# A change to a kernel

A Trainium2 kernel in Tile. Each change is traced through the code before it is run; then its result is given, and at the end why.

## The inputs

From the reference program:

~~~python
D_MODEL = 1024
BATCH = 1
SEQ = 512
DEPTH = 2
N_A_LAYERS = DEPTH // 2
N_B_LAYERS = DEPTH - N_A_LAYERS
CONV_WIDTH = 3
D_FF = 2816
N_HEADS = 8
QK_NOPE_DIM = 128
QK_ROPE_DIM = 64
V_HEAD_DIM = 128
Q_LORA_RANK = 512
KV_LORA_RANK = 256
ROPE_THETA = 10000.0
RMS_EPS = 1e-6
Q_BLOCK = 128
kernel_name = "yoco_shortconv_mla_convffn_trunk"
_drawn_inputs = setup_inputs
def setup_inputs(seed: int = 0) -> dict:
    key = jax.random.key(seed)
    ks = jax.random.split(key, 24)
    f32 = jnp.float32
    def w(k, shape, fan_in):
        return jax.random.normal(k, shape, f32) * (fan_in ** -0.5)
    def gain(k, shape):
        return 1.0 + 0.02 * jax.random.normal(k, shape, f32)
    return {
        "x": jax.random.normal(ks[0], (BATCH, SEQ, D_MODEL), f32),
        "a_mix_norm": gain(ks[1], (N_A_LAYERS, D_MODEL)),
        "a_w_in": w(ks[2], (N_A_LAYERS, D_MODEL, 3 * D_MODEL), D_MODEL),
        "a_conv": w(ks[3], (N_A_LAYERS, CONV_WIDTH, D_MODEL), CONV_WIDTH),
        "a_w_out": w(ks[4], (N_A_LAYERS, D_MODEL, D_MODEL), D_MODEL),
        "b_mix_norm": gain(ks[5], (N_B_LAYERS, D_MODEL)),
        "b_w_dq": w(ks[6], (N_B_LAYERS, D_MODEL, Q_LORA_RANK), D_MODEL),
        "b_q_norm": gain(ks[7], (N_B_LAYERS, Q_LORA_RANK)),
        "b_w_uq": w(ks[8], (N_B_LAYERS, Q_LORA_RANK, N_HEADS * (QK_NOPE_DIM + QK_ROPE_DIM)), Q_LORA_RANK),
        "b_w_o": w(ks[9], (N_B_LAYERS, N_HEADS * V_HEAD_DIM, D_MODEL), N_HEADS * V_HEAD_DIM),
        "kv_in_norm": gain(ks[10], (D_MODEL,)),
        "w_dkv": w(ks[11], (D_MODEL, KV_LORA_RANK + QK_ROPE_DIM), D_MODEL),
        "kv_norm": gain(ks[12], (KV_LORA_RANK,)),
        "w_ukv": w(ks[13], (KV_LORA_RANK, N_HEADS * (QK_NOPE_DIM + V_HEAD_DIM)), KV_LORA_RANK),
        "ffn_norm": gain(ks[14], (DEPTH, D_MODEL)),
        "ffn_w_up": w(ks[15], (DEPTH, D_MODEL, 2 * D_FF), D_MODEL),
        "ffn_conv": w(ks[16], (DEPTH, CONV_WIDTH, 2 * D_FF), CONV_WIDTH),
        "ffn_w_down": w(ks[17], (DEPTH, D_FF, D_MODEL), D_FF),
        "final_norm": gain(ks[18], (D_MODEL,)),
    }
def setup_inputs(seed=0):
    import zlib
    import numpy as np
    out = dict(_drawn_inputs(seed))
    spreads = {}
    factors = {'b_mix_norm': 8.0,
     'b_q_norm': 8.0,
     'kv_in_norm': 8.0,
     'kv_norm': 8.0,
     'ffn_norm': 3.442,
     'final_norm': 2.9}
    for name, (base, spread) in spreads.items():
        noise = np.random.default_rng([zlib.crc32(name.encode()), seed]).standard_normal(out[name].shape)
        drawn = base * np.exp(spread * noise) if base else spread * noise
        out[name] = __import__('jax').numpy.asarray(drawn.astype(out[name].dtype))
    for name, factor in factors.items():
        out[name] = (out[name] * factor).astype(out[name].dtype)
    return out
~~~

## The kernel

This version passes the check below. Parts that the changes do not touch are left out, as marked.

~~~python
from contextlib import ExitStack
import numpy as np
import concourse.bass as bass
import concourse.tile as tile
from concourse import mybir
from concourse.masks import make_identity
from concourse._compat import with_exitstack
F32 = mybir.dt.float32
F32R = mybir.dt.float32r
AF = mybir.ActivationFunctionType
ALU = mybir.AluOpType
AX = mybir.AxisListType
P = 128
T = 512
D = 1024
# ... lines 16 to 24 stand in the diff
CB = 8
NEG = -3.0e38
G_MIX, G_FFN, G_KV, G_B, G_Q, G_C = 0, 8, 24, 32, 40, 44
C_A = 46
C_F = C_A + 24
NV = C_F + 2 * 3 * 2 * NFF
ORDER = [("v", 0), ("v", 1), ("r", 0), ("p", 0), ("r", 1), ("p", 1)]
for _h in range(NH):
    ORDER += [("s", _h)] + ([("a", _h - 1)] if _h else [])
    if _h < 6:
        ORDER += [("p", _h + 2)]
    elif _h == 6:
        ORDER += [("w", 1, 4, 8)]
    else:
        ORDER += [("w", 2, 4, 6)]
    ORDER += [("t", _h)]
# ... lines 41 to 89 stand in the diff
    ident = cp.tile([P, P], F32, name="ident")
    make_identity(nc, ident)
    ones_f = cp.tile([P, P], F32, name="ones_f")
    nc.gpsimd.memset(ones_f, 1.0)
    ones = cp.tile([P, P], F32R, name="ones")
    V.tensor_copy(ones, ones_f)
    S.activation(ones_f, ones_f, AF.Copy)
    def col(c):
        return pv[:, c:c + 1]
    def mm3(ps, w, a, start, stop):
        (wh, wl), (ah, al) = w, a
# ... lines 101 to 108 stand in the diff
                mid()
            mm3(ps, W.take(), a, i == 0, i == n - 1)
        return ps
    def pair(pool, tag, bufs):
        return (pool.tile([P, T], F32R, tag=tag + "H", name=nm(tag + "H"), bufs=bufs),
                pool.tile([P, T], F32R, tag=tag + "L", name=nm(tag + "L"), bufs=bufs))
    def split(pool, tag, bufs, src, gain=None):
        hi, lo = pair(pool, tag, bufs)
        if gain is None:
            S.activation(hi, src, AF.Copy)
            V.tensor_tensor(lo, src, hi, op=ALU.subtract)
        else:
            S.activation(hi, src, AF.Copy, scale=gain)
            V.scalar_tensor_tensor(lo, src, gain, hi, op0=ALU.mult, op1=ALU.subtract)
        return hi, lo
    class Norm:
        def __init__(self):
            self.acc = ap_.tile([P, T], F32, tag="acc", name=nm("acc"), bufs=1)
            self.n = 0
        def add(self, src):
            if self.n == 0:
                S.activation(self.acc, src, AF.Square)
            else:
                sq = ap_.tile([P, T], F32, tag="sq", name=nm("sq"), bufs=2)
                S.activation(sq, src, AF.Square)
                V.tensor_tensor(self.acc, self.acc, sq, op=ALU.add)
            self.n += 1
        def sums(self):
            hi, lo = (ap_.tile([P, T], F32R, tag="sq", name=nm("na"), bufs=2) for _ in range(2))
            S.activation(hi, self.acc, AF.Copy)
            V.tensor_tensor(lo, self.acc, hi, op=ALU.subtract)
            ps = bank()
            PE.matmul(ps, ones, hi, start=True, stop=False)
            PE.matmul(ps, ones, lo, start=False, stop=True)
            c = ap_.tile([P, 16], F32, tag="nc", name=nm("nc"), bufs=2)
            d = ap_.tile([P, T], F32, tag="sq", name=nm("nd"), bufs=2)
            for b in range(4):
                bs = slice(b * P, b * P + P)
                V.tensor_tensor_reduce(out=d[:, bs], in0=ps[:, bs], in1=ident, scale=1.0, scalar=0.0,
                                       op0=ALU.mult, op1=ALU.add, accum_out=c[:, b:b + 1])
            v, t, r, e = (c[:, 4 * i:4 * i + 4] for i in range(4))
            V.tensor_scalar(v, v, 1.0 / (self.n * P), EPS, op0=ALU.mult, op1=ALU.add)
            S.activation(t, v, AF.Sqrt)
            V.reciprocal(r, t)
            V.tensor_tensor(t, v, r, op=ALU.mult)
            V.tensor_tensor(t, t, r, op=ALU.mult)
            V.tensor_scalar(t, t, -0.5, 1.5, op0=ALU.mult, op1=ALU.add)
            V.tensor_tensor(r, r, t, op=ALU.mult)
            rh = ap_.tile([P, 4], F32R, tag="nh", name=nm("nh"), bufs=2)
            S.activation(rh, r, AF.Copy)
            V.tensor_tensor(e, r, rh, op=ALU.subtract)
            self.d, self.r = [], ap_.tile([P, T], F32, tag="rstd", name=nm("rstd"), bufs=2)
            for x in (rh.bitcast(F32), e):
                d = ap_.tile([P, T], F32R, tag="sq", name=nm("nd"), bufs=2)
                for b in range(4):
                    V.tensor_scalar(d[:, b * P:b * P + P], ident, x[:, b:b + 1], None, op0=ALU.mult)
                self.d.append(d)
        def spread(self):
            ps = bank()
            for i, d in enumerate(self.d):
                PE.matmul(ps, ones, d, start=i == 0, stop=i == 1)
            S.activation(self.r, ps, AF.Copy)
    def conv(pool, tag, src, c, step, bufs=2):
        o = pool.tile([P, T], F32, tag=tag, name=nm(tag), bufs=bufs)
        S.activation(o, src, AF.Copy, scale=col(c + 2 * step))
        V.scalar_tensor_tensor(o[:, 1:], src[:, :T - 1], col(c + step), o[:, 1:], op0=ALU.mult, op1=ALU.add)
        V.scalar_tensor_tensor(o[:, 2:], src[:, :T - 2], col(c), o[:, 2:], op0=ALU.mult, op1=ALU.add)
        return o
    def scaled(pool, tag, ps, r, bufs=2):
# ... lines 178 to 209 stand in the diff
            nc.sync.dma_start(t, xT[len(h)])
# ... lines 211 to 285 stand in the diff
        nc.sync.dma_start(mask, tabs[2])
        nc.sync.dma_start(ct, tabs[0:2].rearrange("n p t -> p n t"))
        nc.sync.dma_start(sg, sign)
        cos, sin = (ct[:, i, :] for i in range(2))
        pd = [bank() for _ in range(3)]
        hb = []
# ... lines 292 to 298 stand in the diff
                norm.spread()
                rstd = norm.r
        hg = hb
        cn, norm = [], Norm()
# ... lines 303 to 306 left out
        ks = at.tile([P, T], F32, tag="tm", name="ks", bufs=5)
# ... lines 308 to 326 left out
        vs, kro = {}, []
        def values(half):
            wv = [W.take(4) for _ in range(2)]
            for tb in range(4):
                ps = bank()
                for k in range(2):
                    (wh, wl), (ch, cl) = wv[k], ckv[k]
                    ts_ = slice(tb * P, tb * P + P)
# ... lines 335 to 341 stand in the diff
                G.tensor_tensor(kr, kr, cos, op=ALU.mult)
                G.tensor_tensor(ks, ks, sin, op=ALU.mult)
                V.scalar_tensor_tensor(kr, ks, sg, kr, op0=ALU.mult, op1=ALU.add)
                kro.extend(split(at, "kr", 1, kr))
        qr = []
        def rope(half):
            pa, pb = gemm(ql), gemm(ql, None if half else normq.spread)
            a, b = (scaled(at, "tm", ps, normq.r, 5) for ps in (pa, pb))
            t, u = (at.tile([P, T], F32, tag="tm", name=nm("rp"), bufs=5) for _ in range(2))
            G.tensor_tensor(u, b, sin, op=ALU.mult)
            V.tensor_tensor(t, a, cos, op=ALU.mult)
            V.tensor_tensor(a, a, sin, op=ALU.mult)
# ... lines 354 to 360 stand in the diff
                    nc.sync.dma_start(q[32 * r:32 * r + 32, :].bitcast(F32), s[32 * i:32 * i + 32, :].bitcast(F32))
                qr.append(q)
        qk, es, pts, os_, sums = {}, {}, {}, {}, {}
        def project(hd):
            pk, pq = gemm(ckv), gemm(ql)
# ... lines 366 to 368 left out
        def scores(hd):
            kn, qn = qk.pop(hd)
# ... lines 371 to 388 left out
        def turn(hd):
            pts[hd] = pt = [at.tile([P, 1664], F32R, tag=f"pt{i}", name=nm("pt"), bufs=1) for i in range(2)]
            for i in range(4):
# ... lines 392 to 395 left out
                src = tp[:, :n].rearrange("p (j c) -> p j c", c=P)
# ... lines 397 to 399 left out
        def attend(hd):
            ps, pt = bank(), pts.pop(hd)
            for j in range(4):
                vh, vl = (x[:, (hd % 4) * P:(hd % 4) * P + P] for x in vs[j, hd // 4])
                ph, pl = (x[:, 512 * j:384 * j + 512] for x in pt)
                o = ps[:, j * P:]
# ... lines 406 to 427 stand in the diff
                for k in range(4):
                    PE.transpose(tp[tb][:, k * P:k * P + P], h[4 * half + k][:, tb * P:tb * P + P], ident)
            for tb in range(4):
                r[tb, half] = ap_.tile([P, T], F32, tag="h", name=nm("r"), bufs=KD)
# ... lines 432 to 567 stand in the diff
    parts = [c(i["a_mix_norm"][0]), c(i["ffn_norm"][0]), c(i["ffn_norm"][1]), c(i["kv_in_norm"]),
             c(i["b_mix_norm"][0]), c(i["b_q_norm"][0]), c(i["kv_norm"]), c(i["a_conv"][0]),
             c(i["ffn_conv"][0]), c(i["ffn_conv"][1])]
    return np.ascontiguousarray(np.concatenate(parts, axis=1))
def _tables():
# ... lines 573 to 578 left out
    return np.stack([np.tile(c, (4, 1)), np.tile(s, (4, 1)), mask]).astype(f)
def kernel(**inputs):
# ... lines 581 to 592 left out
    args = [nc.dram_tensor(k, a.shape, F32, kind="ExternalInput").ap() for k, a in arrays.items()]
    args.append(nc.dram_tensor("out", (T, D), F32, kind="ExternalOutput").ap())
# ... lines 595 to 598 left out
~~~

## The check

Each version is built for the chip and then run in the instruction-level simulator with its race detector on. The run must end, and the outputs must be finite and agree with the reference within bounds. A version can fail by a data race, a semaphore race, a deadlock, NaN or inf, wrong values, a read of memory that it has not written, or a refusal by the build. The simulator fills memory that was never written with NaN and refuses most reads of bytes that still belong to an earlier tile. Tile gives a tile its slot at its first write; tiles of one tag take their slots in the order in which the code first writes them, while other ready work may be reordered; a deadlock over slots is found when the kernel is built.

## Change 1, to the kernel above

~~~diff
--- before.py
+++ after.py
@@ -16,9 +16,12 @@
 KD = D // P
 DFF = 2816
 NFF = DFF // P
-SPLIT = 11
-AHEAD = 2
-POOL = range(106, 122, 2)
+FFN = [("p", 0), ("p", 1), ("p", 2), ("p", 3), ("Q", 4), ("Q", 6), ("D", 0, 0, 2), ("p", 8), ("Q", 9), ("Q", 11),
+       ("p", 13), ("Q", 14), ("D", 1, 0, 2), ("Q", 16), ("p", 18), ("Q", 19), ("D", 2, 0, 1), ("p", 21),
+       ("D", 2, 1, 2), ("D", 3, 0, 2)]
+PARTS = [(0, 6), (6, 14), (14, 18), (18, 22)]
+HID = 8
+POOL = {"W11", "W12", "S1", "W22", "S3"}
 NH = 8
 EPS = 1e-6
 SCALE = 192 ** -0.5
@@ -41,49 +44,185 @@
     ORDER += {3: [("w", 0, 0, 4)], 4: [("w", 0, 4, 8)], 5: [("w", 1, 0, 4)], 6: [("w", 2, 0, 4)],
               7: [("w", 2, 6, 8)]}.get(_h, [])
 ORDER += [("a", 7), ("w", 3, 0, 8)]
+def slots():
+    out, open_ = [], None
+    for what, *a in FFN:
+        if what == "Q":
+            out.append(("P1", a[0]))
+            if open_ is not None:
+                out += [("P4", open_), ("P3", open_), ("P6", a[0]), ("P2", a[0]), ("P5", a[0]), ("P7", a[0])]
+            else:
+                out += [("P2", a[0]), ("P6", a[0]), ("P5", a[0]), ("P7", a[0])]
+            open_ = a[0]
+        else:
+            out.append((what, *a))
+            if open_ is not None:
+                out += [("P4", open_), ("P3", open_)]
+                open_ = None
+    return out
+PROD = {"P1": ("W11", "B", True, 0), "P2": ("W12", "A", True, 2), "P6": ("S2", "B", False, 6),
+        "P5": ("S1", "C", True, 4), "P7": ("S3", "B", False, 5), "P4": ("W22", "B", False, 7),
+        "P3": ("S4", "C", False, 3)}
+class Plan:
+    def __init__(self):
+        self.kinds, self.loads, self.part = [], [], []
+    def plain(self, blocks):
+        for b in blocks:
+            self.part.append(b)
+            if len(self.part) == CB:
+                self.kinds.append("plain")
+                self.loads.append(self.part)
+                self.part = []
+    def cols(self, name, m, ks):
+        self.plain((name, k, m) for k in ks)
+    def prod(self, p, name, j):
+        assert not self.part
+        kind = PROD[p][0]
+        self.kinds.append(kind)
+        def raw(row, half):
+            return [(name, 2 * i + half, row * NFF + j + s) for s in range(2) for i in range(KD // 2)]
+        for k, row, half in (("W11", 0, 0), ("W11", 1, 0), ("W11", 1, 1), ("W12", 0, 1)):
+            if k == kind:
+                self.loads.append(raw(row, half))
+def plan():
+    p = Plan()
+    for k in range(KD):
+        for t in (1, 2, 0):
+            p.cols("win", t * KD, [k])
+    for m in range(1, KD):
+        for t in (1, 2, 0):
+            p.cols("win", t * KD + m, range(KD))
+    for m in range(KD):
+        p.cols("wout", m, range(KD))
+    def ffn(layer):
+        for what, j, *h in slots():
+            if what == "p":
+                p.cols(f"up{layer}", j, range(KD))
+                p.cols(f"up{layer}", NFF + j, range(KD))
+            elif what == "D":
+                for half in range(*h):
+                    if layer == 0:
+                        for m in range(4 * half, 4 * half + 4):
+                            p.cols("dn0", m, range(*PARTS[j]))
+                    else:
+                        for k in range(*PARTS[j]):
+                            p.plain(("dn1", k, 4 * half + c) for c in range(4))
+            else:
+                p.prod(what, f"up{layer}", j)
+    ffn(0)
+    for k in range(KD):
+        p.plain(("wd", k, m) for m in range(3))
+    for m in range(4):
+        p.cols("wq", m, range(KD))
+    for what, n, *ms in ORDER:
+        if what == "v":
+            for k in range(2):
+                p.plain(("wv", k, m) for m in range(4 * n, 4 * n + 4))
+        elif what == "r":
+            for m in range(2):
+                p.cols("rope", 2 * n + m, range(4))
+        elif what == "p":
+            p.cols("wk", n, range(2))
+            p.cols("qn", n, range(4))
+        elif what == "w":
+            for m in range(*ms):
+                p.cols("wo", m, (2 * n, 2 * n + 1))
+    ffn(1)
+    assert not p.part
+    return p
 class Weights:
     def __init__(self, nc, pool, src, prefetch):
         self.nc, self.pool, self.src = nc, pool, src
-        self.n = src.shape[0]
-        self.raw, self.ready, self.pos, self.prefetch = [], [], 0, prefetch
-    def load(self, a=0, z=CB):
+        self.kinds = plan().kinds
+        self.n = len(self.kinds)
+        self.raw, self.ready, self.done, self.pos, self.prefetch = 0, [], 0, 0, prefetch
+        self.first, self.group, self.extra = [], {}, None
+    def tile(self, tag, d, pool=None, bufs=3):
+        return (pool or self.pool).tile([P, CB * P], d, tag=tag, name=f"{tag}{self.raw}_{len(self.ready)}", bufs=bufs)
+    def load(self, t, a=0, z=CB):
+        s = slice(a * P, z * P)
+        self.nc.sync.dma_start(t[:, s], self.src[self.raw][:, s])
+        if z == CB:
+            self.raw += 1
+        return t
+    def raw_tile(self):
+        return self.tile("wraw", F32)
+    def spare(self):
+        return self.tile("xr", F32, self.extra, 5)
+    def split(self, raw, a=0, z=CB, engine=None):
         if a == 0:
-            c = len(self.raw)
-            self.raw.append([self.pool.tile([P, CB * P], d, tag=t, name=f"{t}{c}", bufs=3)
-                             for t, d in (("wraw", F32), ("whi", F32R), ("wlo", F32R))])
-        s = slice(a * P, z * P)
-        self.nc.sync.dma_start(self.raw[-1][0][:, s], self.src[len(self.raw) - 1][:, s])
-    def split(self, a=0, z=CB):
-        if a == 0:
-            self.ready.append(self.raw[len(self.ready)])
-        raw, hi, lo = (t[:, a * P:z * P] for t in self.ready[-1])
+            self.ready.append((self.tile("whi", F32R), self.tile("wlo", F32R)))
+        hi, lo = (t[:, a * P:z * P] for t in self.ready[-1])
+        raw = raw[:, a * P:z * P]
         self.nc.scalar.activation(hi, raw, AF.Copy)
-        e = self.nc.gpsimd if len(self.ready) in POOL else self.nc.vector
-        e.tensor_tensor(lo, raw, hi, op=ALU.subtract)
+        (engine or self.nc.vector).tensor_tensor(lo, raw, hi, op=ALU.subtract)
+    def prepare(self):
+        c = len(self.ready)
+        kind, g, V, G = self.kinds[c], self.group, self.nc.vector, self.nc.gpsimd
+        e = G if kind in POOL or c in POOL else V
+        if kind == "plain":
+            raw = self.first.pop(0) if self.first else self.load(self.raw_tile())
+        elif kind == "W11":
+            raw = g["11"] = self.load(self.raw_tile())
+            for n in ("21", "22"):
+                g[n] = self.load(self.spare())
+        elif kind == "S2":
+            g["s3"], g["s2"] = self.spare(), self.spare()
+            V.tensor_tensor(g["s3"], g["11"], g["21"], op=ALU.add)
+            V.tensor_tensor(g["s2"], g["s3"], g["22"], op=ALU.add)
+            raw = g["s2"]
+        elif kind == "W12":
+            raw = g["12"] = self.load(self.spare())
+        elif kind == "S1":
+            raw = g["21"]
+            self.sum(raw, g["22"])
+        elif kind == "S3":
+            raw = g["s3"]
+        elif kind == "W22":
+            raw = g["22"]
+        else:
+            raw = g["s2"]
+            self.sum(raw, g["12"])
+        self.split(raw, engine=e)
+    def sum(self, a, b):
+        self.nc.vector.tensor_tensor(a, a, b, op=ALU.add)
+    def ahead(self):
+        while len(self.ready) < min(self.n, self.done + 1 + self.prefetch):
+            self.prepare()
     def take(self, n=1):
-        c, o = divmod(self.pos, CB)
-        assert o + n <= CB
-        while len(self.ready) < min(self.n, c + 1 + self.prefetch):
-            if len(self.raw) == len(self.ready):
-                self.load()
-            self.split()
+        o = self.pos
+        assert o + n <= CB and self.kinds[self.done] == "plain"
+        self.ahead()
+        hi, lo = self.ready[self.done]
         self.pos += n
-        raw, hi, lo = self.ready[c]
+        if self.pos == CB:
+            self.pos, self.done = 0, self.done + 1
         return hi[:, o * P:(o + n) * P], lo[:, o * P:(o + n) * P]
+    def chunk(self, kind):
+        assert self.pos == 0 and self.kinds[self.done] == kind
+        self.ahead()
+        self.done += 1
+        return self.ready[self.done - 1]
 @with_exitstack
 def trunk(ctx: ExitStack, tc: tile.TileContext, xT, wst, pvec, tabs, sign, gfin, out):
     nc = tc.nc
     V, S, G, PE = nc.vector, nc.scalar, nc.gpsimd, nc.tensor
-    cp = ctx.enter_context(tc.tile_pool(name="cp", bufs=1))
-    wp = ctx.enter_context(tc.tile_pool(name="wp", bufs=1))
-    ap_ = ctx.enter_context(tc.tile_pool(name="ap", bufs=1))
-    pp = ctx.enter_context(tc.tile_pool(name="pp", bufs=8, space=bass.MemoryType.PSUM))
+    def open_(name, side):
+        p = tc.tile_pool(name=name, bufs=1, side=side, reuse_waits="tile")
+        return p, p.__enter__()
+    def close(p):
+        p[0].__exit__(None, None, None)
+    cp = ctx.enter_context(tc.tile_pool(name="cp", bufs=1, side="left"))
+    wp = ctx.enter_context(tc.tile_pool(name="wp", bufs=1, side="left"))
+    ap_ = ctx.enter_context(tc.tile_pool(name="ap", bufs=1, side="left"))
+    pp = ctx.enter_context(tc.tile_pool(name="pp", bufs=4, space=bass.MemoryType.PSUM))
     uid = [0]
     def nm(s):
         uid[0] += 1
         return f"{s}_{uid[0]}"
-    def bank():
-        return pp.tile([P, T], F32, tag="ps", name=nm("ps"))
+    def bank(tag=None):
+        uid[0] += 1
+        return pp.tile([P, T], F32, tag=tag or f"p{uid[0] % 2}", name=nm("ps"), bufs=4)
     W = Weights(nc, wp, wst, 2)
     pv = cp.tile([P, NV], F32, name="pv")
     G.dma_start(pv[:, :G_FFN], pvec[:, :G_FFN])
@@ -101,8 +240,8 @@
         PE.matmul(ps, wh, ah, start=start, stop=False)
         PE.matmul(ps, wh, al, start=False, stop=False)
         PE.matmul(ps, wl, ah, start=False, stop=stop)
-    def gemm(slabs, mid=None):
-        ps = bank()
+    def gemm(slabs, mid=None, tag=None):
+        ps = bank(tag)
         n = len(slabs)
         for i, a in enumerate(slabs):
             if mid and i == n // 2:
@@ -178,32 +317,134 @@
         o = pool.tile([P, T], F32, tag=tag, name=nm(tag), bufs=bufs)
         V.tensor_tensor(o, ps, r, op=ALU.mult)
         return o
-    def ups(fp, layer, j0, j1, hg, rstd, between=None):
-        hid = []
-        def rest(j, pss):
-            cs = []
-            for u in range(2):
-                n = scaled(fp, f"gn{u}", pss[u], rstd[0])
-                cs.append(conv(fp, f"gc{u}", n, C_F + layer * 6 * NFF + u * NFF + j, 2 * NFF))
-            S.activation(cs[0], cs[0], AF.Silu)
-            V.tensor_tensor(cs[0], cs[0], cs[1], op=ALU.mult)
-            hid.append(split(fp, "hid", SPLIT + AHEAD + 1, cs[0]))
-        for j in range(j0, j1):
-            mid = norm.sums if rstd[0] is None and j > j0 else None
-            pss = [gemm(hg, mid), gemm(hg)]
-            if rstd[0] is None and j == j0:
-                first = pss
-                continue
-            if mid:
-                norm.spread()
-                rstd[0] = norm.r
-                rest(j - 1, first)
-            rest(j, pss)
-            if between and j0 + 1 < j < j0 + 4:
-                between(j - j0 - 2)
-        return hid
+    def start_x(xp):
+        return [tuple(xp.tile([P, 8 * 256], F32R, tag="x" + t, name=nm("x" + t), bufs=KD // 2) for t in "HL")
+                for _ in range(KD // 2)]
+    def slab(x, k, c):
+        hi, lo = (t[:, (k % 2) * T:(k % 2) * T + T] for t in x[k // 2])
+        S.activation(hi, h[k], AF.Copy, scale=col(c + k))
+        V.scalar_tensor_tensor(lo, h[k], col(c + k), hi, op0=ALU.mult, op1=ALU.subtract)
+        return hi, lo
+    def ffn(fp, layer, x, rstd, down, between=None):
+        c0, q = G_FFN + layer * KD, 256
+        hid, pend, acc, first = {}, [], {}, []
+        hg = [tuple(t[:, (k % 2) * T:(k % 2) * T + T] for t in x[k // 2]) for k in range(KD)]
+        def work(n):
+            for _ in range(min(n, len(pend))):
+                pend.pop(0)()
+        def sums(i):
+            v, w = (fp.tile([P, 4 * q], F32, tag="xs", name=nm("xs"), bufs=3) for _ in range(2))
+            for k in (2 * i, 2 * i + 1):
+                S.activation(v[:, (k % 2) * T:(k % 2) * T + T], h[k], AF.Copy, scale=col(c0 + k))
+            x11, x12, x21, x22 = (v[:, b * q:b * q + q] for b in range(4))
+            t1, t3, n2, t4 = (w[:, b * q:b * q + q] for b in range(4))
+            V.tensor_tensor(t1, x11, x12, op=ALU.subtract)
+            V.tensor_tensor(t3, x22, x12, op=ALU.subtract)
+            V.scalar_tensor_tensor(n2, t1, -1.0, x22, op0=ALU.mult, op1=ALU.subtract)
+            V.scalar_tensor_tensor(t4, n2, -1.0, x21, op0=ALU.mult, op1=ALU.subtract)
+            hi, lo = (t[:, 4 * q:] for t in x[i])
+            S.activation(hi, w, AF.Copy)
+            V.tensor_tensor(lo, w, hi, op=ALU.subtract)
+        def tail(j, g, u):
+            def conv1(src, n):
+                c = C_F + layer * 6 * NFF + n * NFF + j
+                o = bank("p1")
+                S.activation(o, src, AF.Copy, scale=col(c + 4 * NFF))
+                V.scalar_tensor_tensor(o[:, 1:], src[:, :T - 1], col(c + 2 * NFF), o[:, 1:], op0=ALU.mult, op1=ALU.add)
+                V.scalar_tensor_tensor(o[:, 2:], src[:, :T - 2], col(c), o[:, 2:], op0=ALU.mult, op1=ALU.add)
+                return o
+            def one():
+                sg = fp.tile([P, T], F32, tag="sg", name=nm("sg"), bufs=1)
+                S.activation(sg, conv1(g, 0), AF.Silu)
+                cell.append(sg)
+            def two():
+                o = conv1(u, 1)
+                V.tensor_tensor(o, o, cell[0], op=ALU.mult)
+                hid[j] = split(fp, "hid", HID, o)
+            cell = []
+            pend.extend([one, two])
+        def pair(j, pss):
+            xs = fp.tile([P, 2, T], F32, tag="xs", name=nm("xs"), bufs=3)
+            for n in range(2):
+                V.tensor_tensor(xs[:, n], pss[n], rstd[0], op=ALU.mult)
+            tail(j, xs[:, 0], xs[:, 1])
+        def product(p, j):
+            kind, b, begins, xb = PROD[p]
+            if b not in acc.setdefault(j, {}):
+                acc[j][b] = bank("p0")
+            ps, (wh, wl) = acc[j][b], W.chunk(kind)
+            for i in range(KD // 2):
+                ah, al = (t[:, xb * q:xb * q + q] for t in x[i])
+                for s in range(2):
+                    w = slice((s * KD // 2 + i) * P, (s * KD // 2 + i) * P + P)
+                    o, z = ps[:, s * q:s * q + q], i == KD // 2 - 1
+                    PE.matmul(o, wh[:, w], ah, start=begins and i == 0 and s == 0, stop=False, skip_group_check=True)
+                    PE.matmul(o, wh[:, w], al, start=False, stop=False, skip_group_check=True)
+                    PE.matmul(o, wl[:, w], ah, start=False, stop=z, skip_group_check=True)
+        def after(p, j):
+            a = acc[j]
+            def keep(tag):
+                a[tag] = fp.tile([P, T], F32, tag=tag, name=nm(tag), bufs=2 if tag == "kb" else 1)
+                S.activation(a[tag], a["B"], AF.Copy)
+            def out(n, half, src, sign):
+                o = a["x"][n][:, :, half * q:half * q + q]
+                r = rstd[0]
+                r = bass.AP(r.tensor, r.offset + half * q, [r.ap[0], [0, 2], [1, q]])
+                src = src.rearrange("p (s t) -> p s t", s=2)
+                if sign > 0:
+                    V.tensor_tensor(o, src, r, op=ALU.mult)
+                else:
+                    V.scalar_tensor_tensor(o, src, -1.0, r, op0=ALU.mult, op1=ALU.mult)
+            def add(b, tag):
+                t = fp.tile([P, T], F32, tag="ct", name=nm("ct"), bufs=1)
+                V.tensor_tensor(t, a[b], a[tag], op=ALU.add)
+                return t
+            if p == "P1":
+                keep("ka")
+            elif p == "P6":
+                keep("kb")
+            elif p == "P2":
+                a["x"] = [fp.tile([P, 2, T], F32, tag="xs", name=nm("xs"), bufs=3) for _ in range(2)]
+                out(0, 0, add("A", "ka"), 1)
+            elif p == "P7":
+                keep("kc")
+                out(1, 1, add("C", "kc"), -1)
+            elif p == "P4":
+                out(1, 0, a["B"], -1)
+            elif p == "P3":
+                out(0, 1, add("C", "kb"), 1)
+                for s in range(2):
+                    tail(j + s, a["x"][0][:, s], a["x"][1][:, s])
+        for what, j, *hs in slots():
+            if what == "p":
+                mid = norm.sums if rstd[0] is None and first else None
+                pss = [gemm(hg, mid, "p1")]
+                work(1)
+                pss.append(gemm(hg, None, "p1"))
+                if rstd[0] is None and not first:
+                    first.append((j, pss))
+                    continue
+                if mid:
+                    norm.spread()
+                    rstd[0] = norm.r
+                    pair(*first[0])
+                    pend.extend(lambda i=i: sums(i) for i in range(KD // 2))
+                pair(j, pss)
+                if between and j in (2, 3):
+                    pend.append(lambda n=j - 2: between(n))
+                work(2)
+            elif what == "D":
+                for half in range(*hs):
+                    for _ in down(j, half, hid):
+                        work(1)
+            else:
+                product(what, j)
+                after(what, j)
+                work(1)
+        work(len(pend))
     h, hg = [], []
     norm = Norm()
+    hp = open_("hg0", "left")
     def load_x(n):
         for _ in range(n):
             t = ap_.tile([P, T], F32, tag="h", name=nm("h"), bufs=KD)
@@ -211,75 +452,91 @@
             h.append(t)
     def split_x(n):
         for _ in range(n):
-            hg.append(split(ap_, "hg", KD, h[len(hg)], col(G_MIX + len(hg))))
+            hg.append(split(hp[1], "hg", KD, h[len(hg)], col(G_MIX + len(hg))))
     warm = bank()
     for i in range(24):
         PE.matmul(warm[:, :P], ones, ones, start=True, stop=True)
+    w0 = [W.raw_tile() for _ in range(3)]
     load_x(1)
-    W.load(0, 3)
+    W.load(w0[0], 0, 3)
     load_x(1)
-    W.load(3, 8)
+    W.load(w0[0], 3, 8)
     load_x(1)
-    W.load()
+    W.load(w0[1])
     load_x(2)
-    W.load()
+    W.load(w0[2])
     load_x(3)
     nc.sync.dma_start(pv[:, G_FFN:], pvec[:, G_FFN:])
     split_x(1)
-    W.split(0, 3)
+    W.split(w0[0], 0, 3)
     split_x(1)
-    W.split(3, 8)
+    W.split(w0[0], 3, 8)
     split_x(1)
-    W.split()
+    W.split(w0[1])
     split_x(2)
-    W.split()
+    W.split(w0[2])
     split_x(3)
-    with tc.tile_pool(name="f0", bufs=1) as fp:
-        rstd = None
-        ys = []
-        def mix(m, pc, ph, pb):
-            cn = scaled(fp, "gn0", pc, rstd)
-            hn = scaled(fp, "gn1", ph, rstd)
-            V.tensor_tensor(cn, cn, hn, op=ALU.mult)
-            cc = conv(fp, "gc0", cn, C_A + m, KD)
-            bn = scaled(fp, "gc1", pb, rstd)
-            V.tensor_tensor(bn, bn, cc, op=ALU.mult)
-            ys.append(split(fp, "hid", SPLIT + AHEAD + 1, bn))
-        for m in range(KD):
-            if m == 0:
-                pc, ph, pb = (bank() for _ in range(3))
-                for k in range(KD):
-                    for ps in (pc, ph, pb):
-                        mm3(ps, W.take(), hg[k], k == 0, k == KD - 1)
-                for k in range(KD):
-                    norm.add(h[k])
-                first = pc, ph, pb
-                continue
-            pss = [(gemm(hg, norm.sums if m == 1 else None), gemm(hg), gemm(hg))]
-            if m == 1:
-                norm.spread()
-                rstd = norm.r
-                pss.insert(0, first)
-            for i, (pc, ph, pb) in enumerate(pss, m + 1 - len(pss)):
-                mix(i, pc, ph, pb)
-        norm, hg = Norm(), []
-        for m in range(KD):
-            ps = gemm(ys)
+    fpp = open_("f0", "right")
+    fp = fpp[1]
+    rstd = None
+    ys = []
+    def mix(m, pc, ph, pb):
+        cn = scaled(fp, "gn0", pc, rstd)
+        hn = scaled(fp, "gn1", ph, rstd)
+        V.tensor_tensor(cn, cn, hn, op=ALU.mult)
+        cc = conv(fp, "gc0", cn, C_A + m, KD)
+        bn = scaled(fp, "gc1", pb, rstd)
+        V.tensor_tensor(bn, bn, cc, op=ALU.mult)
+        ys.append(split(fp, "hid", KD, bn))
+    for m in range(KD):
+        if m == 0:
+            pc, ph, pb = (bank() for _ in range(3))
+            for k in range(KD):
+                for ps in (pc, ph, pb):
+                    mm3(ps, W.take(), hg[k], k == 0, k == KD - 1)
+            for k in range(KD):
+                norm.add(h[k])
+            first = pc, ph, pb
+            continue
+        pss = [(gemm(hg, norm.sums if m == 1 else None), gemm(hg), gemm(hg))]
+        if m == 1:
+            norm.spread()
+            rstd = norm.r
+            pss.insert(0, first)
+        for i, (pc, ph, pb) in enumerate(pss, m + 1 - len(pss)):
+            mix(i, pc, ph, pb)
+    close(hp)
+    xp = open_("x0", "left")
+    W.extra = xp[1]
+    norm, x = Norm(), start_x(xp[1])
+    for m in range(KD):
+        ps = gemm(ys)
+        V.tensor_tensor(h[m], ps, h[m], op=ALU.add)
+        slab(x, m, G_FFN)
+        norm.add(h[m])
+    close(fpp)
+    fpp = open_("f1", "right")
+    hp, hg = [], []
+    def down0(part, half, hid):
+        nonlocal norm
+        if part == 3 and half == 0:
+            close(xp)
+            hp.append(open_("hg1", "left"))
+            norm = Norm()
+        for m in range(4 * half, 4 * half + 4):
+            ps = gemm([hid[j] for j in range(*PARTS[part])])
             V.tensor_tensor(h[m], ps, h[m], op=ALU.add)
-            hg.append(split(ap_, "hg", KD, h[m], col(G_FFN + m)))
-            norm.add(h[m])
-        rstd, hid = [None], []
-        for part in range(2):
-            hid += ups(fp, 0, len(hid), SPLIT + AHEAD if part == 0 else NFF, hg, rstd)
-            if part == 1:
-                norm, hg = Norm(), []
-            for m in range(KD):
-                ps = gemm(hid[part * SPLIT:(part + 1) * SPLIT])
-                V.tensor_tensor(h[m], ps, h[m], op=ALU.add)
-                if part == 1:
-                    hg.append(split(ap_, "hg", KD, h[m], col(G_KV + m)))
-                    norm.add(h[m])
-    with tc.tile_pool(name="at", bufs=1) as at:
+            if part == 3:
+                hg.append(split(hp[0][1], "hg", KD, h[m], col(G_KV + m)))
+                norm.add(h[m])
+            yield
+    ffn(fpp[1], 0, x, [None], down0)
+    close(fpp)
+    hp = hp[0]
+    ao = open_("ao", "right")
+    aa = open_("at", "right")
+    at = aa[1]
+    if True:
         mask = at.tile([P, T], F32, name="mask")
         ct = at.tile([P, 2, T], F32, name="ct")
         sg = at.tile([P, 1], F32, name="sg")
@@ -292,7 +549,7 @@
         for k in range(KD):
             for ps in pd:
                 mm3(ps, W.take(), hg[k], k == 0, k == KD - 1)
-            hb.append(split(ap_, "hg", KD, h[k], col(G_B + k)))
+            hb.append(split(hp[1], "hg", KD, h[k], col(G_B + k)))
             if k == 3:
                 norm.sums()
             if k == 6:
@@ -335,7 +592,7 @@
                     PE.matmul(ps, ch[:, ts_], wh, start=k == 0, stop=False)
                     PE.matmul(ps, ch[:, ts_], wl, start=False, stop=False)
                     PE.matmul(ps, cl[:, ts_], wh, start=False, stop=k == 1)
-                vs[tb, half] = split(ap_, "hg", KD, ps)
+                vs[tb, half] = split(hp[1], "hg", KD, ps)
                 if half == 1 and tb == 0:
                     normq.sums()
             if half == 0:
@@ -354,7 +611,7 @@
             G.tensor_tensor(b, b, cos, op=ALU.mult)
             V.tensor_tensor(t, t, u, op=ALU.subtract)
             V.tensor_tensor(a, a, b, op=ALU.add)
-            s1, s2 = split(at, "o", 4, t), split(at, "o", 4, a)
+            s1, s2 = split(ao[1], "o", 4, t), split(ao[1], "o", 4, a)
             for i in range(4):
                 q = at.tile([P, T], F32R, tag="qr", name=nm("qr"), bufs=NH)
                 for r, s in enumerate((s1[0], s2[0], s1[1], s2[1])):
@@ -406,22 +663,29 @@
                 PE.matmul(o, vh, ph, start=j == 0, stop=False)
                 PE.matmul(o, vh, pl, start=False, stop=False)
                 PE.matmul(o, vl, ph, start=False, stop=j == 3)
-            os_[hd] = split(at, "o", 4, ps)
-        norm, hg = Norm(), []
+            os_[hd] = split(ao[1], "o", 4, ps)
+        norm = Norm()
         def output(g, m0, m1):
+            nonlocal aa, xp, x
+            if g == 3:
+                close(aa)
+                close(hp)
+                xp = open_("x1", "left")
+                W.extra, x = xp[1], start_x(xp[1])
             for m in range(m0, m1):
                 ps = gemm([os_[2 * g], os_[2 * g + 1]])
                 V.tensor_tensor(h[m], ps, h[m], op=ALU.add)
                 if g == 3:
-                    hg.append(split(ap_, "hg", KD, h[m], col(G_FFN + KD + m)))
+                    slab(x, m, G_FFN + KD)
                     norm.add(h[m])
         for what, *a in ORDER:
             {"v": values, "r": rope, "p": project, "s": scores, "t": turn, "a": attend, "w": output}[what](*a)
-    with tc.tile_pool(name="f1", bufs=1) as fp:
-        gf = fp.tile([P, D], F32, name="gf")
-        nc.sync.dma_start(gf, gfin.partition_broadcast(P))
-        rstd, hid, r = [None], [], {}
-        ss = [fp.tile([P, 8], F32, name=f"ss{tb}") for tb in range(4)]
+    close(ao)
+    fpp = open_("f2", "right")
+    fp = fpp[1]
+    if True:
+        fin, r = [], {}
+        ss = [ap_.tile([P, 8], F32, name=f"ss{tb}") for tb in range(4)]
         def residual(half):
             tp = [bank() for _ in range(4)]
             for tb in range(4):
@@ -432,136 +696,96 @@
                 S.activation(r[tb, half], tp[tb], AF.Copy)
         def store(tb):
             for i in range(2):
-                x, c = r[tb, i], ss[tb][:, 7:8]
+                x, c, gf = r[tb, i], ss[tb][:, 7:8], fin[0]
                 if i == 0 or tb == 2:
                     S.activation(x, x, AF.Copy, scale=c)
                 else:
                     V.scalar_tensor_tensor(x, x, c, gf[:, T:], op0=ALU.mult, op1=ALU.mult)
                 nc.sync.dma_start(out[tb * P:tb * P + P, i * T:i * T + T], x)
-        for part in range(2):
-            hid += ups(fp, 1, len(hid), SPLIT + AHEAD if part == 0 else NFF, hg, rstd, None if part else residual)
-            sl = hid[part * SPLIT:(part + 1) * SPLIT]
-            for half in range(2):
-                last = part == 1 and half == 1
-                ws = [None] * SPLIT
-                cuts = [[(0, T)]] * 4
+        def down1(part, half, hid):
+            ks = list(range(*PARTS[part]))
+            n, end = len(ks), part == len(PARTS) - 1
+            if end and half == 0:
+                close(xp)
+                fin.extend([open_("fin", "left")])
+                fin.insert(0, fin[0][1].tile([P, D], F32, name="gf"))
+                nc.sync.dma_start(fin[0], gfin.partition_broadcast(P))
+            gf, last = fin[0] if fin else None, end and half == 1
+            ws = [None] * n
+            cuts = [[(0, T)]] * 4
+            if last:
+                cuts = cuts[:3] + [[(0, T // 2), (T // 2, T)]]
+            ps = [[bank() for _ in c] for c in cuts]
+            def step(tb, k, i):
+                a, z = cuts[tb][i]
+                (wh, wl), (ah, al) = (x[:, a:z] for x in ws[k]), (x[:, tb * P:tb * P + P] for x in hid[ks[k]])
+                o = ps[tb][i][:, :z - a]
+                PE.matmul(o, ah, wh, start=k == 0, stop=False)
+                PE.matmul(o, ah, wl, start=False, stop=False)
+                PE.matmul(o, al, wh, start=False, stop=k == n - 1)
+            nk = 0 if last else n
+            for k in range(nk):
+                ws[k] = W.take(4)
+                for tb in range(4):
+                    for i in range(len(cuts[tb])):
+                        step(tb, k, i)
+                yield
+            for k in range(nk, n):
+                ws[k] = W.take(4)
+            for tb in range(4):
+                x, c = r[tb, half], [ss[tb][:, i:i + 1] for i in range(8)]
+                for i, (a, z) in enumerate(cuts[tb]):
+                    for k in range(nk, n):
+                        step(tb, k, i)
+                    V.tensor_tensor(x[:, a:z], ps[tb][i][:, :z - a], x[:, a:z], op=ALU.add)
+                    if end:
+                        sq = ap_.tile([P, T], F32, tag="sq", name=nm("sq"), bufs=2)
+                        if len(cuts[tb]) == 1:
+                            S.activation(sq[:, a:z], x[:, a:z], AF.Square, accum_out=c[half + i])
+                        else:
+                            V.tensor_tensor_reduce(out=sq[:, a:z], in0=x[:, a:z], in1=x[:, a:z], scale=1.0,
+                                                   scalar=0.0, op0=ALU.mult, op1=ALU.add, accum_out=c[half + i])
+                if end and half == 0:
+                    V.tensor_tensor(x, x, gf[:, :T], op=ALU.mult)
+                    V.tensor_scalar(c[3], c[0], 1.0 / D, EPS, op0=ALU.mult, op1=ALU.add)
                 if last:
-                    cuts = cuts[:3] + [[(0, T // 2), (T // 2, T)]]
-                ps = [[bank() for _ in c] for c in cuts]
-                def step(tb, k, i):
-                    a, z = cuts[tb][i]
-                    (wh, wl), (ah, al) = (x[:, a:z] for x in ws[k]), (x[:, tb * P:tb * P + P] for x in sl[k])
-                    o = ps[tb][i][:, :z - a]
-                    PE.matmul(o, ah, wh, start=k == 0, stop=False)
-                    PE.matmul(o, ah, wl, start=False, stop=False)
-                    PE.matmul(o, al, wh, start=False, stop=k == SPLIT - 1)
-                nk = SPLIT - 5 if last else SPLIT
-                for k in range(nk):
-                    ws[k] = W.take(4)
-                    for tb in range(4):
-                        for i in range(len(cuts[tb])):
-                            step(tb, k, i)
-                for k in range(nk, SPLIT):
-                    ws[k] = W.take(4)
-                for tb in range(4):
-                    x, c = r[tb, half], [ss[tb][:, i:i + 1] for i in range(8)]
-                    for i, (a, z) in enumerate(cuts[tb]):
-                        for k in range(nk, SPLIT):
-                            step(tb, k, i)
-                        V.tensor_tensor(x[:, a:z], ps[tb][i][:, :z - a], x[:, a:z], op=ALU.add)
-                        if part == 1:
-                            sq = ap_.tile([P, T], F32, tag="sq", name=nm("sq"), bufs=2)
-                            if len(cuts[tb]) == 1:
-                                S.activation(sq[:, a:z], x[:, a:z], AF.Square, accum_out=c[half + i])
-                            else:
-                                V.tensor_tensor_reduce(out=sq[:, a:z], in0=x[:, a:z], in1=x[:, a:z], scale=1.0,
-                                                       scalar=0.0, op0=ALU.mult, op1=ALU.add, accum_out=c[half + i])
-                    if part == 1 and half == 0:
-                        V.tensor_tensor(x, x, gf[:, :T], op=ALU.mult)
-                        V.tensor_scalar(c[3], c[0], 1.0 / D, EPS, op0=ALU.mult, op1=ALU.add)
-                    if last:
-                        for i in range(len(cuts[tb])):
-                            V.scalar_tensor_tensor(c[3], c[1 + i], 1.0 / D, c[3], op0=ALU.mult, op1=ALU.add)
-                        S.activation(c[4], c[3], AF.Sqrt)
-                        V.reciprocal(c[5], c[4])
-                        V.scalar_tensor_tensor(c[6], c[5], c[5], c[3], op0=ALU.mult, op1=ALU.mult)
-                        V.tensor_scalar(c[6], c[6], -0.5, 1.5, op0=ALU.mult, op1=ALU.add)
-                        V.tensor_tensor(c[7], c[5], c[6], op=ALU.mult)
-                        if tb == 2:
-                            G.tensor_tensor(x, x, gf[:, T:], op=ALU.mult)
-                        store(tb)
-    assert W.pos == W.n * CB
+                    for i in range(len(cuts[tb])):
+                        V.scalar_tensor_tensor(c[3], c[1 + i], 1.0 / D, c[3], op0=ALU.mult, op1=ALU.add)
+                    S.activation(c[4], c[3], AF.Sqrt)
+                    V.reciprocal(c[5], c[4])
+                    V.scalar_tensor_tensor(c[6], c[5], c[5], c[3], op0=ALU.mult, op1=ALU.mult)
+                    V.tensor_scalar(c[6], c[6], -0.5, 1.5, op0=ALU.mult, op1=ALU.add)
+                    V.tensor_tensor(c[7], c[5], c[6], op=ALU.mult)
+                    if tb == 2:
+                        G.tensor_tensor(x, x, gf[:, T:], op=ALU.mult)
+                    store(tb)
+            yield
+        ffn(fp, 1, x, [None], down1, residual)
+    close(fpp)
+    close(fin[1])
+    assert W.done == W.n
 def _blocks(w):
     k, m = w.shape
     return w.reshape(k // P, P, m // P, P).transpose(0, 2, 1, 3)
 def _stream(i):
-    out = []
-    def cols(b, m, ks):
-        out.extend(b[k, m] for k in ks)
-    win = _blocks(i["a_w_in"][0])
-    for k in range(KD):
-        for t in (1, 2, 0):
-            cols(win, t * KD, [k])
-    for m in range(1, KD):
-        for t in (1, 2, 0):
-            cols(win, t * KD + m, range(KD))
-    wout = _blocks(i["a_w_out"][0])
-    for m in range(KD):
-        cols(wout, m, range(KD))
-    def ups(b, lo, hi):
-        for j in range(lo, hi):
-            cols(b, j, range(KD))
-            cols(b, NFF + j, range(KD))
-    up, dn = _blocks(i["ffn_w_up"][0]), _blocks(i["ffn_w_down"][0])
-    ups(up, 0, SPLIT + AHEAD)
-    for m in range(KD):
-        cols(dn, m, range(SPLIT))
-    ups(up, SPLIT + AHEAD, NFF)
-    for m in range(KD):
-        cols(dn, m, range(SPLIT, NFF))
     wd = i["w_dkv"]
-    wd = _blocks(np.concatenate([wd[:, :256], wd[:, 256:], wd[:, 256:]], axis=1))
-    for k in range(KD):
-        out.extend(wd[k])
-    wq = _blocks(i["b_w_dq"][0])
-    for m in range(4):
-        cols(wq, m, range(KD))
     ukv = i["w_ukv"].reshape(256, NH, 2, P)
-    wk = _blocks(ukv[:, :, 0].reshape(256, D))
-    wv = _blocks(ukv[:, :, 1].reshape(256, D))
     uq = i["b_w_uq"][0].reshape(512, NH, 192)
     rope = uq[:, :, 128:].reshape(512, 2, 4, 2, 32).transpose(0, 1, 3, 2, 4).reshape(512, 512)
-    rope = _blocks(rope)
-    qn = _blocks(uq[:, :, :128].reshape(512, D))
-    wo = _blocks(i["b_w_o"][0])
-    for what, n, *ms in ORDER:
-        if what == "v":
-            for k in range(2):
-                out.extend(wv[k, 4 * n:4 * n + 4])
-        elif what == "r":
-            for m in range(2):
-                cols(rope, 2 * n + m, range(4))
-        elif what == "p":
-            cols(wk, n, range(2))
-            cols(qn, n, range(4))
-        elif what == "w":
-            for m in range(*ms):
-                cols(wo, m, (2 * n, 2 * n + 1))
-    up, dn = _blocks(i["ffn_w_up"][1]), _blocks(i["ffn_w_down"][1])
-    def downs(part):
-        for half in range(2):
-            for k in range(part * SPLIT, (part + 1) * SPLIT):
-                out.extend(dn[k, 4 * half:4 * half + 4])
-    ups(up, 0, SPLIT + AHEAD)
-    downs(0)
-    ups(up, SPLIT + AHEAD, NFF)
-    downs(1)
-    n = len(out)
-    assert n % CB == 0
-    a = np.empty((n // CB, P, CB, P), np.float32)
-    for b, x in enumerate(out):
-        a[b // CB, :, b % CB] = x
-    return a.reshape(n // CB, P, CB * P)
+    b = {
+        "win": i["a_w_in"][0], "wout": i["a_w_out"][0],
+        "up0": i["ffn_w_up"][0], "up1": i["ffn_w_up"][1], "dn0": i["ffn_w_down"][0], "dn1": i["ffn_w_down"][1],
+        "wd": np.concatenate([wd[:, :256], wd[:, 256:], wd[:, 256:]], axis=1), "wq": i["b_w_dq"][0],
+        "wk": ukv[:, :, 0].reshape(256, D), "wv": ukv[:, :, 1].reshape(256, D),
+        "rope": rope, "qn": uq[:, :, :128].reshape(512, D), "wo": i["b_w_o"][0],
+    }
+    b = {k: _blocks(w) for k, w in b.items()}
+    loads = plan().loads
+    a = np.empty((len(loads), P, CB, P), np.float32)
+    for c, blocks in enumerate(loads):
+        for o, (name, k, m) in enumerate(blocks):
+            a[c, :, o] = b[name][k, m]
+    return a.reshape(len(loads), P, CB * P)
 def _vectors(i):
     def c(v):
         return np.asarray(v).reshape(-1, P).T
~~~

### Trace

1. Hunks in order.
   - Constants: `SPLIT`/`AHEAD` become `FFN`, `PARTS`, `HID = 8`, and a `POOL` of kind names.
   - `slots()`, `PROD`, `Plan`, `plan()`: the stream order of weight blocks.
   - `Weights`: tags wraw/whi/wlo with 3 buffers, new tag xr with 5 buffers in `W.extra`, and sums in place.
   - Pools get sides. `pp` becomes `bufs=4`. `bank(tag)` uses tags p0 and p1, 4 banks each, chosen by `uid[0] % 2` when no tag is given.
   - `gemm` gains a tag. `ups` becomes `ffn`, with seven products per pair and accumulators A, B, C in p0.
   - Start and mix: `w0` raw tiles; hg moves to its own pool; `x0`, `f1`, `hg1` follow.
   - Attention: `split` targets become `hp[1]` and `ao[1]`; `close` calls move.
   - `down1` is a generator; `gf` moves to pool fin; `_stream` is built from `plan().loads`.

2. Algebra of the products. Row 0 is the gate and row 1 the up projection; K is split by even/odd block and tokens by 256. With s3=W11+W21, s2=s3+W22, S1=W21+W22, S4=s2+W12 and t1=x11-x12, n2=-t1-x22, t4=-n2-x21, t3=x22-x12, this is Winograd's form with row 1 negated.
   - Gate, first half: P1+P2 (A + ka).
   - Gate, second half: P1+P6+P5+P3 (C + kb).
   - Up, first half: -(P1+P6+P7+P4).
   - Up, second half: -(P5+kc).
   - The operand indices 0,2,6,4,5,7,3 match the layout of `x`. Closed by `out(1, 0, a["B"], -1)` and its partners.

3. Raw data lifetimes. Is `g["21"]` changed before S3 needs it? S3 reads `g["s3"]`, computed at S2 from unmodified 11 and 21. S1 then overwrites 21 with 21+22, while 22 itself is kept for W22. `g["s2"]` is summed with 12 for S4. In the Q-after-Q order, P1(new) overwrites `g["11"]`, `g["21"]` and `g["22"]` before P4(old) fetches `g["22"]` by name. Which order does the chunk list have? P1(6) precedes P4(4) in `slots()`, and so in the chunk list: P1 is kind W11, which sets `g["22"]` to the new load, then W22 takes `g["22"]`, the new one.

4. That needs a closer reading. `slots()` with `open_` = 4 and Q 6 emits `("P1", 6)`, then `("P4", 4), ("P3", 4), ("P6", 6)`. `prepare` for W11 of pair 6 runs `for n in ("21", "22"): g[n] = self.load(self.spare())`. Then W22 executes `raw = g["22"]`, which is pair 6's W22, while `product("P4", 4)` adds it into B of pair 4. Nothing in `group` is keyed by pair. S4 is unaffected, since `g["s2"]` and `g["12"]` are still pair 4's. So channels 4 and 5 of the up branch get W22 of 6,7 times t4: finite and wrong, in both layers, if the run gets that far. The same holds at Q9→Q11.

5. PSUM bits in `product`. `start=begins and i == 0 and s == 0` clears the bank's bits; for s=1 the first matmul has start False and finds clear bits, so it overwrites, as the Trainium skill's PSUM page states. P6, P7, P4 and P3 add with the bits set. Closed.

6. Operands. `out` uses a broadcast AP `[[...],[0,2],[1,q]]` with dim 0 kept from `r.ap[0]`, and one PSUM input at most. `add` has one PSUM input (a[b]) and one SBUF. In `two`, o is in PSUM and `cell[0]` in SBUF. GpSimd's e handles `raw` and `hi`, both SBUF. Closed.

7. SBUF peak in ffn, bytes per partition: wp 36864; x0 65536+20480=86016; f1 xs 12288, sg 2048, hid 32768, ka/kb/kc/ct 10240 = 57344; ap_ about 26944 with ss; cp about 2872. The total is about 210040 against about 208 KiB. It fits.

8. PSUM slots. Each untagged `bank()` adds one to `uid`, picks the tag, and `nm` adds one more. Consecutive untagged banks therefore share a tag, and only 4 slots exist in each. Count `uid` exactly.
   - `norm = Norm()`: 1. `warm`: uid 2, p0, ends at 3. `load_x` 8 and `split_x` 16 give 27.
   - m=0: three banks at 28, 30, 32, all p0; ends 33. Seven `sq` names: 40.
   - m=1: gemm at 41 (p1), 42. `sums`: na twice 44, bank at 45 (p1), 46, then nc, nd, nh, rstd, nd, nd: 52. Two gemms: 56, both p1. `spread`: 57, p1; ends 58.
   Live p1 before `spread`: three gemms, with the sums bank released after its four reductions. The fourth slot is free, so mix passes.

9. Continue to the first FFN.
   - Two `mix` calls at 6 names each (cn, hn, conv, bn, split twice): 70.
   - m=2..7: three gemms (6) and one mix (6), six times: 142.
   - `Norm()`: 143. `start_x`: 4 × 2 names: 151.
   - Eight gemms: 16, plus seven `sq` names: 174. `slab` names nothing.

10. `ffn` layer 0, slot `("p", 0)`: `gemm(hg, mid, "p1")` and `gemm(hg, None, "p1")`, uid 178. Both banks go into `first`, then `continue`; their reader is `pair(*first[0])`, whose `V.tensor_tensor(xs[:, n], pss[n], rstd[0], ...)` needs `rstd[0]`.
    - Slot `("p", 1)`: gemm in p1, uid 180, third live bank. At its middle `norm.sums`: na to 182, bank at 183, odd, p1: fourth slot. Then six names: 190.
    - Second gemm, p1, uid 192: takes the slot freed by the sums reductions. Four p1 banks are now live, all unread.
    - `norm.spread()`: bank at 193, odd, p1. It is the fifth.

11. Can any of the four be released first? All are read only by `pair`, against `rstd[0] = norm.r`. `norm.r` is written by `S.activation(self.r, ps, AF.Copy)` from the spread bank itself. Its matmul needs a p1 slot, and p1 slots need `pair`, which needs `norm.r`. Could reordering help? Tiles of one tag are first written in code order, so the fourth gemm's bank comes before spread's. If its first write is delayed, spread's is delayed too. The cycle has no exit. p0 stands empty at that time but is a different tag.

12. Recheck of the count's parity. `Norm()` plus seven `sq` names is 8, even; gemm, mix, `start_x` and sums (10) are all even. The parity before both spreads is therefore the same, even, giving p1. Mix survives because its `first` banks were drawn before the seven odd names, in p0; `ffn` names p1 explicitly for `first`. No hidden line lies on this path: `gemm`, `split`, `conv`, `scaled` and `Norm` are printed.

13. Remaining places. `down1` takes four same-tag banks while B and C may hold p0; its parity depends on left-out attention lines, so it is not judged. The five banks of the last half are written tb by tb (`nk = 0 if last`), so the fifth can follow the first's release.

14. Weighing. The slot cycle in the first FFN is certain on every schedule and is found when the kernel is built, before any value is computed. The stale `g["22"]` of step 4 would give wrong values, but only in a version that builds. The forecast is a deadlock over p1 banks at `norm.spread()` in layer 0.

Verdict before the run: it deadlocks (chance of passing: 4 in 100).

### Result

The version deadlocked.

~~~text
DeadlockException: Deadlock detected!
Tile ps_194_1576 (needed by I-1577, InstMatmult from kernel.py::308) is waiting for a slot of tag 'p1' of pool 'pp' (bufs=4); all of that tag's slots are held by ps_176_1418, ps_178_1449, ps_180_1480, ps_192_1545.
Tile whi40_39_1645 (needed by I-1647, InstActivation from kernel.py::157) is waiting for a slot of tag 'whi' of pool 'wp' (bufs=3); all of that tag's slots are held by whi37_36_1483, whi38_37_1548, whi39_38_1604.
Tile wraw48_52_2173 (needed by I-2174, InstDMACopy from kernel.py::144) is waiting for a slot of tag 'wraw' of pool 'wp' (bufs=3); all of that tag's slots are held by wraw39_39_1643, wraw40_40_1697, wraw44_45_1912.
Tile xr46_45_1916 (needed by I-1917, InstDMACopy from kernel.py::144) is waiting for a slot of tag 'xr' of pool 'x0' (bufs=5); all of that tag's slots are held by xr41_40_1699, xr43_41_1742, xr44_42_1791, xr44_42_1792, xr45_45_1914.
If the tiles on a line above must be live at the same time, raise bufs= for their tag or give some of them another tag.
  line 819, in kernel: with tile.TileContext(nc) as tc:
~~~

## Trying a fix

Steps 10 and 11 found it: `ps_194_1576` is the `spread` bank, and `ps_176`, `ps_178`, `ps_180`, `ps_192` are the unread gemms filling `p1`. Step 4's stale `g["22"]` needs a queue; step 13's four-bank groups, `residual` likewise, need a tag clear of B and C.

~~~diff
--- before.py
+++ after.py
@@ -167,4 +167,5 @@
             for n in ("21", "22"):
                 g[n] = self.load(self.spare())
+            g.setdefault("open", []).append(g["22"])
         elif kind == "S2":
             g["s3"], g["s2"] = self.spare(), self.spare()
@@ -180,5 +181,5 @@
             raw = g["s3"]
         elif kind == "W22":
-            raw = g["22"]
+            raw = g["open"].pop(0)
         else:
             raw = g["s2"]
@@ -304,5 +305,5 @@
                 self.d.append(d)
         def spread(self):
-            ps = bank()
+            ps = bank("p0")
             for i, d in enumerate(self.d):
                 PE.matmul(ps, ones, d, start=i == 0, stop=i == 1)
@@ -688,5 +689,5 @@
         ss = [ap_.tile([P, 8], F32, name=f"ss{tb}") for tb in range(4)]
         def residual(half):
-            tp = [bank() for _ in range(4)]
+            tp = [bank("p1") for _ in range(4)]
             for tb in range(4):
                 for k in range(4):
@@ -716,5 +717,5 @@
             if last:
                 cuts = cuts[:3] + [[(0, T // 2), (T // 2, T)]]
-            ps = [[bank() for _ in c] for c in cuts]
+            ps = [[bank("p1") for _ in c] for c in cuts]
             def step(tb, k, i):
                 a, z = cuts[tb][i]
~~~

In both FFNs `p0` is empty at `spread`; in the mix it joins three `first` banks, making four. The queue hands each W22 its own pair's tile: three old and two new `xr` tiles make exactly five. `residual` and `down1` get four `p1` banks, with tail banks waiting behind them. The remaining risks are the attention banks on left-out lines, now four per tag, tight `xs` slots that rely on reordering, and rounding in the products. A pass is more likely than not. Chance of passing: 71 in 100.

The patched version passed the check.

The pass confirms that the slot cycle is gone, though the patched version was not run on a chip. The patch cures the fault without undoing the Winograd form. It gives up the counter's choice of tag for `spread`, `residual` and `down1`. The queue and the two `p1` tags had no run alone. The forecast's "get four `p1` banks" misses that `cuts[:3] + [[(0, T // 2), (T // 2, T)]]` makes five in the last half. `norm.sums` still takes its tag from the counter.

## Why change 1 failed

The rule that decides the case, that one more live tile waits while all `bufs=4` slots of its tag are held, comes from the code and the message. A wait that the waiting tile's own result would have to end has no exit. The earlier kernel drew all banks from one tag of 8, enough for the five needed here. The second fault has its own rule: a dictionary entry names only the tile stored last, so a tile still owed to an older pair needs its own place, such as a first-in, first-out queue.

On a chip. The build stops while the instructions are being ordered, so no program exists and nothing reaches a chip.

The trace in hindsight. Steps 10 to 12 decided it: the recount of `uid` and of the held slots agrees with the message. Step 7's total recounts to about 210040 bytes. Step 4's stale `g["22"]` was traced by the build but its values were never computed. The patched version mends it with a queue and agrees with the reference; no run tested that fault alone. Step 13 left the tag parity in `down1` open because attention lines are left out. The patched version fixes that tag to `p1`, so the result does not settle whether the parity would have failed.

To carry over. When one PSUM tag is divided into several and the tag follows a shared name counter, recount that counter wherever banks are held unread. Check that a bank whose result those banks await, such as the one producing a norm's scale, can still get a slot of its tag.
